# A change to a kernel

A Trainium2 kernel in Tile. Each change is traced through the code before it is run; then its result is given, and at the end why.

## The inputs

From the reference program:

~~~python
D_MODEL = 1024
BATCH = 1
SEQ = 256
DEPTH = 2
GRID_W = 64
CTX_LEN = 256
EPS = 1e-6
F32 = jnp.float32
D_MIX = D_MODEL
N_MIXERS = 4
D_GROUP = D_MIX // N_MIXERS
HY_ORDER = 2
HY_HEADS = 4
HY_SHORT = 3
HY_EMB = 33
HY_BANDS = (HY_EMB - 1) // 2
HY_FFN = 64
HY_TARGET = 1e-2
HY_FAST_PCT = 0.3
HY_SLOW_PCT = 1.5
GM_CHUNK = 128
GM_HEADS = 4
CV_WIDTH = 31
CV_GROUPS = 4
MLA_HEADS = 4
MLA_NOPE = 64
MLA_ROPE = 32
MLA_V = 64
MLA_Q_RANK = 192
MLA_KV_RANK = 128
ROPE_BASE = 10000.0
ATTN_BLOCK = 128
N_EXPERTS = 16
N_EXPERT_GROUPS = 4
EXPERTS_PER_GROUP = N_EXPERTS // N_EXPERT_GROUPS
TOP_K = 2
GROUP_SCORE_TOPK = 2
D_EXPERT = 512
HY_COLS = (HY_ORDER + 1) * D_GROUP
GM_COLS = 2 * D_GROUP
CV_COLS = 2 * D_GROUP
MQ_COLS = MLA_Q_RANK
MKV_COLS = MLA_KV_RANK + MLA_ROPE
HY_OFF = 0
GM_OFF = HY_OFF + HY_COLS
CV_OFF = GM_OFF + GM_COLS
MQ_OFF = CV_OFF + CV_COLS
MKV_OFF = MQ_OFF + MQ_COLS
IN_COLS = MKV_OFF + MKV_COLS
kernel_name = "hybrid_hymba_flow_block"
~~~

The reference program's inputs, by name, type and shape:

~~~text
x: float32 [1, 256, 1024]
c: float32 [1, 1024]
ctx: float32 [1, 256, 1024]
c_ctx: float32 [1024]
ada_w: float32 [2, 1024, 6144]
ada_b: float32 [2, 6144]
norm1_g: float32 [2, 1024]
norm2_g: float32 [2, 1024]
w_in: float32 [2, 1024, 2144]
hy_short_w: float32 [2, 3, 768]
hy_short_b: float32 [2, 768]
hy_f_w1: float32 [2, 33, 64]
hy_f_b1: float32 [2, 64]
hy_f_freq: float32 [2, 64]
hy_f_w2: float32 [2, 64, 64]
hy_f_b2: float32 [2, 64]
hy_f_w3: float32 [2, 64, 1024]
hy_bias: float32 [2, 2, 256]
gm_ln_g: float32 [2, 256]
gm_ln_b: float32 [2, 256]
gm_ws: float32 [2, 4, 128, 128]
gm_bs: float32 [2, 4, 128]
cv_dw_w: float32 [2, 31, 256]
cv_dw_b: float32 [2, 256]
cv_ln_g: float32 [2, 256]
cv_ln_b: float32 [2, 256]
mla_qa_norm: float32 [2, 192]
w_uq: float32 [2, 192, 384]
mla_kva_norm: float32 [2, 128]
w_ukv: float32 [2, 128, 512]
mix_norm_g: float32 [2, 1024]
w_out: float32 [2, 1024, 1024]
w_router: float32 [1024, 16]
router_bias: float32 [16]
exp_w_gate: float32 [2, 16, 1024, 512]
exp_w_up: float32 [2, 16, 1024, 512]
exp_w_down: float32 [2, 16, 512, 1024]
final_norm_g: float32 [1024]
~~~

## The kernel

This version passes the check below. Parts that the changes do not touch are left out, as marked.

~~~python
import math
from contextlib import ExitStack
import numpy as np
import concourse.bass as bass
import concourse.tile as tile
from concourse import mybir
from concourse._compat import with_exitstack
F32 = mybir.dt.float32
F32R = mybir.dt.float32r
I32 = mybir.dt.int32
AF = mybir.ActivationFunctionType
OP = mybir.AluOpType
AX = mybir.AxisListType
ET = mybir.EngineType
PSUM = bass.MemoryType.PSUM
DRAM = bass.MemoryType.DRAM
D = 1024
L = 256
NE = 16
EPS = 1e-6
# ... lines 21 to 31 stand in the diff
TWO_PI_LO = 2.0 * math.pi - 6.28125
MAGIC = 12582912.0
# ... lines 34 to 38 left out
    at, out = 0, {}
    for name, n in parts:
        out[name] = (at, n)
        at += n
    return out, at
# ... lines 44 to 50 stand in the diff
PAR, NPAR = _offsets([
    ("hsw", 18), ("hsb", 6), ("hyb", 4), ("cvw", 62), ("cvb", 2), ("cvg", 2), ("cvl", 2),
# ... lines 53 to 55 left out
FPAR, NFPAR = _offsets([("fq", 1), ("b1", 1), ("b2", 1), ("w1", 64), ("w2", 64), ("pad", 125), ("zt", 256),
                        ("w3", 1024)])
MISC, NMISC = _offsets([("ct", 256), ("n1g", 16), ("n2g", 16), ("adab", 192), ("wr", 256), ("rb", 16)])
# ... lines 59 to 67 left out
    def run(self, until=None):
        while self.tasks and until not in self.events:
# ... lines 70 to 96 left out
def hybrid_block_kernel(ctx: ExitStack, tc: tile.TileContext, xin, const, fconst, par, fpar, misc, fng,
                        ada, win, wout, exps, out, dump=None, upto=99):
    nc = tc.nc
    P = 128
    kc = ctx.enter_context(tc.tile_pool(name="kc", bufs=1))
    ring = ctx.enter_context(tc.tile_pool(name="ring", bufs=1))
    psp = ctx.enter_context(tc.tile_pool(name="psp", bufs=1, space=PSUM))
    drp = ctx.enter_context(tc.tile_pool(name="drp", bufs=1, space=DRAM))
    def right(name, bufs=1):
        return tc.tile_pool(name=name, bufs=bufs, side="right")
    def bank(tag="tp"):
        return psp.tile([P, 512], F32, name="b_" + tag, tag=tag, bufs=BANKS[tag])
    class Ring:
        def __init__(self, pool, size, tag):
            self.pool, self.size, self.tag, self.users = pool, size, tag, []
    class Stream:
# ... lines 113 to 134 left out
        def take(self, *spec):
            assert self.plan[self.taken] == spec, (self.plan[self.taken], spec)
            self.taken += 1
            return self.held.pop(self.taken - 1)
        def done(self, n=1):
            self.done_ += n
            self.pump()
# ... lines 142 to 149 left out
    main = Stream(Ring(ring, RING, "w"))
# ... lines 151 to 158 left out
    def mm(out_, lhsT, rhs, **kw):
# ... lines 160 to 162 left out
        cols = lhsT.shape[1]
        tiles = (4 if cols <= 32 else 2 if cols <= 64 else 1) if "tile_position" in kw else 1
# ... lines 165 to 167 left out
            loom.spent += max(n / 2400.0, 0.06)
        nc.tensor.matmul(out_, lhsT=lhsT, rhs=rhs, **kw)
# ... lines 170 to 178 stand in the diff
        ctx_wide.close()
    ctx_wide = ExitStack()
    cst = kc.tile([P, NCONST], F32, name="cst")
    msc = kc.tile([P, NMISC], F32, name="msc")
    def C(name, a=0, b=None):
        at, n = CONST[name]
        return cst[:, at + a:at + (n if b is None else b)]
    def MS(name, a=0, b=None):
        at, n = MISC[name]
        return msc[:, at + a:at + (n if b is None else b)]
    ident = C("ident")
    ones = C("ones")
    mT = [kc.tile([P, 6, 8, 2], F32, name=f"mT{l}") for l in range(2)]
    half = kc.tile([P, 1], F32, name="half")
    nc.gpsimd.memset(half, -0.5)
    def inv_sqrt(pool, src, n, tag):
        r = pool.tile([P] + list(src.shape[1:]), F32, name=tag)
        nc.vector.tensor_scalar(r, src, 1.0 / n, EPS, op0=OP.mult, op1=OP.add)
        nc.gpsimd.tensor_tensor(r, r, half.to_broadcast(list(r.shape)) if len(r.shape) == 2 else
                                half[:, None, :].to_broadcast(list(r.shape)), op=OP.pow)
        return r
    rr = {"n": 0}
    def copy(dst, src):
        rr["n"] += 1
        if rr["n"] % 2:
            nc.scalar.activation(dst, src, AF.Copy)
# ... lines 205 to 210 stand in the diff
        b = bank("md")
        for k in range(8):
            g = k % 4
            mm(b[32 * g:32 * g + 32, :L], lhsT=sT[:, k, :], rhs=w[:, k * L:(k + 1) * L],
               start=(k < 4), stop=(k >= 4), tile_position=(0, 32 * g))
        mods.done()
        r = rowp.tile([P, L], F32, name="rows")
# ... lines 218 to 222 left out
        at = l * 96 + a * 4
# ... lines 224 to 230 left out
    def mod_rest():
        yield "h"
        for l, cols in ((0, ada_rest), (1, ada_first + ada_rest)):
            for a in cols:
                yield from mod_cols(l, a)
                yield 2.5
    def bcast(v, h, c):
        b = bank("ob")
        for q in range(4):
            nc.tensor.matmul(b[:, q * P:(q + 1) * P], lhsT=v[:, 4 * h + q, c:c + 1].to_broadcast([P, P]), rhs=ident,
# ... lines 241 to 247 stand in the diff
    def spectra(l, slot, KS):
        fs, w3 = fcs[f"fs{l}"], fcs[f"w3{l}"]
        def sine(src, b0):
            a = slot("sna")
            n = a[:64, L:]
            a = a[:64, :L]
            nc.vector.tensor_scalar(a, src, fs[:64, b0:b0 + 1], fs[:64, 0:1], op0=OP.add, op1=OP.mult)
            nc.vector.tensor_scalar(n, a, 1.0 / (2.0 * math.pi), MAGIC, op0=OP.mult, op1=OP.add)
# ... lines 256 to 270 left out
        ks = [slot("ks").rearrange("p (o c) -> p o c", o=2) for _ in range(2)]
# ... lines 272 to 325 left out
    def mix(l):
        T = 4 if l == 0 else 2
        N = T * P
        S = N // L
        with ExitStack() as mctx:
# ... lines 331 to 336 left out
            def slot(name):
                return sl.tile([P, 512], F32, name=name, tag="sl")
# ... lines 339 to 347 left out
            if l == 0:
                for t in range(4):
                    xres[t] = xp.tile([P, D], F32, name=f"x{t}")
# ... lines 351 to 371 left out
                q.dma_start(xres[2], xin[2])
                q.dma_start(xres[3], xin[3])
                mods.pump()
                nc.scalar.activation(sT.rearrange("p k m -> p (k m)"), MS("ct"), AF.Silu)
                loom.add(mod_first(), 0)
                loom.add(spectra(0, slot, KS), 1)
# ... lines 378 to 383 stand in the diff
                loom.add(late_loads(), 0)
            else:
# ... lines 386 to 391 left out
            def norm():
                ss = sm.tile([P, 4, 2], F32, name="ss", bufs=1)
                for t in range(4):
                    if l == 0:
                        yield ("at", T_X[t])
                    src = [xres[t][:, h * 512:(h + 1) * 512] for h in range(2)]
# ... lines 398 to 402 left out
                    dst = [slot("xs") for _ in range(2)]
# ... lines 404 to 412 left out
                for i in range(4):
                    if l == 0:
                        yield f"mod{4 + i}"
                    bs_ = []
# ... lines 417 to 447 left out
            def split(src, n=D):
                wh = wp.tile([P, D], F32R, name="wh", tag="wh")
                wl = wp.tile([P, D], F32R, name="wl", tag="wl")
                nc.scalar.activation(wh[:, :n], src, AF.Copy)
                nc.gpsimd.tensor_tensor(wl[:, :n], src, wh[:, :n].bitcast(F32), op=OP.subtract)
                return wh, wl
            def mm3(dst, lhs, rhs, first, last, shared=False):
                for i, (a, b_) in enumerate(((0, 0), (1, 0), (0, 1))):
                    mm(dst, lhsT=lhs[a], rhs=rhs[b_], start=first and i == 0, stop=last and i == 2,
                       skip_group_check=shared)
# ... lines 458 to 793 left out
                        st = sm.tile([P, 6], F32, name="st")
# ... lines 795 to 847 left out
            yh = hp.tile([P, 8, 512], F32R, name="yh", tag="hh")
            yl = hp.tile([P, 8, 512], F32R, name="yl", tag="hl")
            for k in ORDER:
                y = ys32[k]
# ... lines 852 to 947 stand in the diff
            V.tensor_tensor(n1, s4[:, :, :, 0], s4[:, :, :, 1], op=OP.min)
            V.tensor_tensor(m2, s4[:, :, :, 2], s4[:, :, :, 3], op=OP.max)
# ... lines 950 to 956 left out
            def first_max(dst, vals, weights, n):
                V.tensor_reduce(red, vals, axis=AX.X, op=OP.max)
                V.tensor_tensor(dst, vals, red.to_broadcast([P, T, n]), op=OP.is_equal)
                V.tensor_tensor(dst, dst, weights[:, None, :].to_broadcast([P, T, n]), op=OP.mult)
                V.tensor_reduce(red, dst, axis=AX.X, op=OP.max)
                V.tensor_tensor(dst, dst, red.to_broadcast([P, T, n]), op=OP.is_equal)
            mg = rt("mg", 4)
            first_max(mg, gs, C("wg"), 4)
            V.tensor_scalar(mg, mg, 1.0, 1e30, op0=OP.subtract, op1=OP.mult)
            V.tensor_tensor(s4, s4, mg[:, :, :, None].to_broadcast([P, T, 4, 4]), op=OP.add)
            oh = [rt("oh1", 16), rt("oh2", 16)]
# ... lines 968 to 1052 stand in the diff
                aT = ew.tile([P, 4, 64], F32, name="aTe", tag="aTe")
                copy(aT.rearrange("p f s -> p (f s)"), b[:, :256])
                b = bank("sc")
                for f in range(4):
                    for j in range(2):
# ... lines 1058 to 1147 stand in the diff
    close_wide()
    with tc.tile_pool(name="fin", bufs=2) as fp:
        fg = fp.tile([P, D], F32, name="fg", bufs=1)
        nc.scalar.dma_start(fg, bass.AP(tensor=fng.tensor, offset=fng.offset, ap=[[0, P], [1, D]]))
        ss = fp.tile([P, 2], F32, name="ssf", bufs=1)
        for t in range(2):
            o = fp.tile([P, D], F32, name="of")
# ... lines 1155 to 1158 left out
def _constants():
    c = np.zeros((128, NCONST), np.float32)
    fc = np.zeros((128, NFCONST), np.float32)
    def put(name, a):
        a = np.asarray(a)
        dst, (at, n) = (c, CONST[name]) if name in CONST else (fc, FCONST[name])
        dst[:a.shape[0], at:at + n] = a.reshape(a.shape[0], -1)
# ... lines 1166 to 1195 left out
    put("cosq", np.tile(cq, (4, 1)))
    put("sinq", np.tile(sq, (4, 1)))
# ... lines 1198 to 1200 left out
    put("ktab", kt)
# ... lines 1202 to 1204 left out
    put("dec", decay.reshape(2, 128, L).transpose(1, 0, 2))
    w = (2.0 * math.pi * np.arange(L, dtype=np.float32) / L).astype(np.float32)
    f = np.linspace(1e-4, 15, 16, dtype=np.float32)
# ... lines 1208 to 1213 stand in the diff
    put("gsel", (p[:, None] // 64) == np.arange(2)[None, :])
    put("wg", np.tile(4 - np.arange(4), (128, 1)))
    put("we", np.tile(16 - np.arange(16), (128, 1)))
    return c, fc, zt
def _pack(i):
# ... lines 1219 to 1224 left out
    for l in range(2):
        def put(name, v):
            at, n = PAR[name]
            par[l, :v.shape[0], at:at + n] = v.reshape(v.shape[0], -1)
        def cols(v):
# ... lines 1230 to 1237 left out
        at = PAR["qa"][0]
# ... lines 1239 to 1244 left out
        put("glg", np.tile(f["gm_ln_g"][l], (128, 1)))
# ... lines 1246 to 1250 left out
        at = PAR["uq"][0]
# ... lines 1252 to 1267 left out
    wr = np.zeros((128, 8, 32), np.float32)
    wr[:, :, :16] = f["w_router"].reshape(8, 128, 16).transpose(1, 0, 2)
    def putm(name, v):
        at, n = MISC[name]
# ... lines 1272 to 1274 left out
    putm("rb", np.tile(f["router_bias"], (128, 1)))
# ... lines 1276 to 1295 left out
    for n, at in (("exp_w_gate", 0), ("exp_w_up", 512)):
# ... lines 1297 to 1302 left out
def kernel(**inputs):
# ... lines 1304 to 1310 left out
    for name in _INS:
        v = packed[name]
        arrays[f"in_{name}_dram"] = v
        args.append(nc.dram_tensor(f"in_{name}_dram", v.shape, _mybir.dt.from_np(v.dtype), kind="ExternalInput").ap())
    args.append(nc.dram_tensor("out_0_dram", (1, L, D), F32, kind="ExternalOutput").ap())
# ... lines 1316 to 1319 left out
~~~

## The check

Each version is built for the chip and then run in the instruction-level simulator with its race detector on. The run must end, and the outputs must be finite and agree with the reference within bounds. A version can fail by a data race, a semaphore race, a deadlock, NaN or inf, wrong values, a read of memory that it has not written, or a refusal by the build. The simulator fills memory that was never written with NaN and refuses most reads of bytes that still belong to an earlier tile. Tile gives a tile its slot at its first write; tiles of one tag take their slots in the order in which the code first writes them, while other ready work may be reordered; a deadlock over slots is found when the kernel is built. The race detector takes semaphore waits and drains, with what follows from them, as order. Queue order serves between TensorE's matmuls and transposes, except in the row-tile case below; on another engine it does not order a compute instruction's write after an earlier compute instruction's read, whatever the distance. It also counts as data races, when nothing orders them, two engines on one PSUM bank and 32-partition quadrant, reads included; two matmuls from different row tiles of one tiling mode into one bank and quadrant; and two Pool instructions in which different Q7 cores both read or both write the same 16 partitions, the cores being counted from each operand's start partition. A wait on an engine's compute instruction covers its earlier compute instructions. Most reads of SBUF or PSUM bytes last written under another tensor's name are refused, padding included.

## Change 1, to the kernel above

~~~diff
--- before.py
+++ after.py
@@ -21,11 +21,11 @@
 CH = 2048
 RING = 2
 ARING = 3
-WIDE = 5
+WIDE, WIDER = (3, 3), (4, 4)
 BANKS = {"tp": 1, "md": 1, "pj": 2, "sc": 2, "ob": 2}
 ORDER = (0, 1, 6, 7, 4, 5, 2, 3)
 MANUAL = {ET.PE}
-SLOTS = (26, 26)
+SLOTS = (24, 24)
 BLK = 64
 QSCALE = 1.0 / math.sqrt(96.0)
 TWO_PI_HI = 6.28125
@@ -44,7 +44,7 @@
 CONST, NCONST = _offsets([
     ("ident", 128), ("ones", 128), ("sel", 2), ("df", 1024), ("upper", 128), ("gblk", 128), ("rep", 128),
     ("di", 1024), ("cosq", 256), ("sinq", 256), ("ktab", 512),
-    ("iota", 128), ("tid", 4), ("stk", 16), ("wg", 4), ("we", 16), ("gsel", 2),
+    ("iota", 128), ("iota2", 256), ("tid", 4), ("stk", 16), ("wg", 4), ("we", 16), ("gsel", 2),
 ])
 NFIRST, NLATE = CONST["df"][0], CONST["upper"][0]
 FCONST, NFCONST = _offsets([("kx0", 256), ("ki0", 256), ("dec", 512)])
@@ -170,9 +170,10 @@
     def transpose(out_, in_, idn):
         loom.spent += 0.215
         nc.tensor.transpose(out_, in_, idn)
-    def open_wide(name):
-        main.rings += [Ring(ctx_wide.enter_context(tc.tile_pool(name=name, bufs=WIDE)), WIDE, "w"),
-                       Ring(ring, ARING, "m")]
+    def open_wide(name, size, mods_too=True):
+        main.rings.append(Ring(ctx_wide.enter_context(tc.tile_pool(name=name, bufs=size)), size, "w"))
+        if mods_too:
+            main.rings.append(Ring(ring, ARING, "m"))
         main.pump()
     def close_wide():
         del main.rings[1:]
@@ -205,6 +206,7 @@
         else:
             nc.vector.tensor_copy(dst, src)
     rowp = ctx.enter_context(tc.tile_pool(name="rowp", bufs=2))
+    rp = ctx.enter_context(tc.tile_pool(name="rp", bufs=1))
     def mod_cols(l, a):
         v, i = divmod(a, 4)
         w = mods.take("ada", l, a)
@@ -241,7 +243,7 @@
                              start=True, stop=True)
         return b
     hbuf = drp.tile([512, D], F32, name="hbuf")
-    ybuf = [drp.tile([1024, D], F32, name=f"ybuf{l}") for l in range(2)]
+    ybuf = drp.tile([1024, D], F32, name="ybuf")
     kbuf = drp.tile([P, 5, 512], F32, name="kbuf")
     xres = {}
     fcs = {}
@@ -378,6 +380,10 @@
                 loom.add(spectra(1, slot, [slot("KT") for _ in range(5)]), 2)
                 def late_loads():
                     yield ("at", 33.0)
+                    zero = slot("zero")
+                    nc.gpsimd.memset(zero, 0.0)
+                    nc.gpsimd.dma_start(ybuf.rearrange("(p r) (a d) -> p (r a) d", p=P, d=512),
+                                        zero[:, None, :].to_broadcast([P, 16, 512]))
                     main.pump()
                     nc.sync.dma_start(pr, par[l])
                     nc.sync.dma_start(cst[:, NLATE:], const[:, NLATE:])
@@ -852,96 +858,118 @@
                 nc.scalar.activation(yh[:, k, :N], y[:, :N], AF.Copy)
                 nc.vector.tensor_tensor(yl[:, k, :N], y[:, :N], yh[:, k, :N].bitcast(F32), op=OP.subtract)
             vctx.close()
-            open_wide(f"wide{l}")
-            sb = mctx.enter_context(right(f"sb{l}"))
-            g1 = [sb.tile([P, D], F32, name=f"g1{c}") for c in range(S)]
+            hx = None
+            if l:
+                hp2 = ctx_wide.enter_context(tc.tile_pool(name="hx", bufs=1))
+                hx = [hp2.tile([P, T, D], F32R, name=n) for n in ("hxh", "hxl")]
+            open_wide(f"wide{l}", WIDE[l])
             with tc.manual_schedule(engines={ET.PE}):
-                for q in range(4):
-                    w = main.take("wout", l, q)
-                    bs_ = [bank(("pj", "sc")[q % 2]) for _ in range(T // 2)]
-                    pieces = [split(w[:, kh * D:(kh + 1) * D]) for kh in range(2)]
-                    for j, kk in enumerate(ORDER):
-                        wh, wl = pieces[kk // 4]
-                        ks = slice((kk % 4) * L, (kk % 4 + 1) * L)
-                        for t in range(T):
-                            ts_ = slice(t * P, (t + 1) * P)
-                            mm3(bs_[t // 2][:, (t % 2) * L:(t % 2 + 1) * L], (yh[:, kk, ts_], yl[:, kk, ts_]),
-                                (wh[:, ks], wl[:, ks]), j == 0 and t % 2 == 0, j == 7 and t % 2 == 1, True)
-                    main.done()
-                    if q == 0:
-                        for c in range(S):
-                            for h in range(2):
-                                copy(g1[c][:, h * 512:(h + 1) * 512], bcast(mT[l][:, 2], h, c))
-                    qs = slice(q * L, (q + 1) * L)
+                return project(l, T, S, yh, yl, split, mm3, hx)
+    def project(l, T, S, yh, yl, split, mm3, hx):
+        N = T * P
+        V = nc.vector
+        with ExitStack() as pctx:
+            sb = pctx.enter_context(right(f"sb{l}"))
+            ar = sb.tile([P, 8, 2], F32, name="ar")
+            V.scalar_tensor_tensor(ar, mT[l][:, 4], 1.0,
+                                   MS("n2g", l * 8, l * 8 + 8)[:, :, None].to_broadcast([P, 8, 2]),
+                                   op0=OP.add, op1=OP.mult)
+            wr = MS("wr").rearrange("p (k e) -> p k e", e=32)
+            wra = sb.tile([P, S, 8, 32], F32, name="wra")
+            sw = sb.tile([P, S, 16], F32, name="sw")
+            b = bank()
+            for c in range(S):
+                V.tensor_tensor(wra[:, c], wr, ar[:, :, c:c + 1].to_broadcast([P, 8, 32]), op=OP.mult)
+                for k in range(8):
+                    nc.tensor.matmul(b[:, c * 16:(c + 1) * 16], lhsT=mT[l][:, 3, k, c:c + 1].to_broadcast([P, P]),
+                                     rhs=wr[:, k, :16], start=(k == 0), stop=(k == 7))
+            V.tensor_copy(sw.rearrange("p c e -> p (c e)"), b[:, :16 * S])
+            a2, s2 = [[sb.tile([P, D], F32, name=f"{n}{c}") for c in range(S)] for n in ("a2", "s2")]
+            ssq = sb.tile([P, T, 4], F32, name="ssq")
+            lg = bank("md")
+            def after(q, bs_, g1):
+                qs = slice(q * L, (q + 1) * L)
+                for t in range(T):
+                    o = sb.tile([P, L], F32, name="o", bufs=3)
+                    V.tensor_mul(o, bs_[t // 2][:, (t % 2) * L:(t % 2 + 1) * L], g1[:, t // 2])
+                    (nc.gpsimd if t % 2 else V).tensor_tensor(xres[t][:, qs], xres[t][:, qs], o, op=OP.add)
+                    nc.scalar.activation(sb.tile([P, L], F32, name="junk", bufs=2), xres[t][:, qs], AF.Square,
+                                         accum_out=ssq[:, t, q:q + 1])
+                for j in range(2):
+                    k = 2 * q + j
+                    b = bank("ob")
                     for t in range(T):
-                        o = sb.tile([P, L], F32, name="o", bufs=3)
-                        nc.vector.tensor_mul(o, bs_[t // 2][:, (t % 2) * L:(t % 2 + 1) * L], g1[t // 2][:, qs])
-                        nc.gpsimd.tensor_tensor(xres[t][:, qs], xres[t][:, qs], o, op=OP.add)
+                        nc.tensor.transpose(b[:, t * P:(t + 1) * P], xres[t][:, k * P:(k + 1) * P], ident)
+                    hk = sb.tile([P, N], F32, name="hk", bufs=2)
+                    copy(hk, b[:, :N])
+                    g = 32 * (k % 4)
+                    for c in range(S):
+                        cs = slice(c * L, (c + 1) * L)
+                        nc.tensor.matmul(lg[g:g + 32, cs], lhsT=wra[:, c, k, :], rhs=hk[:, cs],
+                                         start=(k < 4 and c == 0), stop=(k >= 4 and c == S - 1), tile_position=(0, g),
+                                         skip_group_check=True)
+            late = None
+            for q in range(4):
+                w = main.take("wout", l, q)
+                bs_ = [bank(("pj", "sc")[q % 2]) for _ in range(T // 2)]
+                g1 = sb.tile([P, S, L], F32, name="g1", bufs=2)
+                b = bank()
+                for c in range(S):
+                    for j in range(2):
+                        at = c * L + j * P
+                        nc.tensor.matmul(b[:, at:at + P], lhsT=mT[l][:, 2, 2 * q + j, c:c + 1].to_broadcast([P, P]),
+                                         rhs=ident, start=True, stop=True)
+                copy(g1.rearrange("p c d -> p (c d)"), b[:, :S * L])
+                pieces = [split(w[:, kh * D:(kh + 1) * D]) for kh in range(2)]
+                for j, kk in enumerate(ORDER):
+                    wh, wl = pieces[kk // 4]
+                    ks = slice((kk % 4) * L, (kk % 4 + 1) * L)
+                    for t in range(T):
+                        ts_ = slice(t * P, (t + 1) * P)
+                        mm3(bs_[t // 2][:, (t % 2) * L:(t % 2 + 1) * L], (yh[:, kk, ts_], yl[:, kk, ts_]),
+                            (wh[:, ks], wl[:, ks]), j == 0 and t % 2 == 0, j == 7 and t % 2 == 1, True)
+                main.done()
+                if late:
+                    after(*late)
+                late = q, bs_, g1
+                if q < 2:
+                    for c in range(S):
+                        copy(a2[c][:, q * 512:(q + 1) * 512], bcast(ar, q, c))
+                        copy(s2[c][:, q * 512:(q + 1) * 512], bcast(mT[l][:, 3], q, c))
+            after(*late)
             if dump is not None:
                 for t in range(T):
                     dump(f"xmid{l}_{t}", xres[t])
-    sT = kc.tile([P, 8, 32], F32, name="sT")
-    xp = ctx.enter_context(tc.tile_pool(name="xp", bufs=1))
-    def moe(l):
-        T = 4 if l == 0 else 2
-        N = T * P
-        S = N // L
-        NTOK = N
-        with ExitStack() as mctx:
-            ep = mctx.enter_context(right(f"ep{l}"))
-            ew = mctx.enter_context(right(f"ew{l}", 2))
-            G = [ep.tile([P, D], F32, name=f"G{i}") for i in range(3)]
-            Y = [ep.tile([P, D], F32, name=f"Y{i}") for i in range(2)]
-            for g in G + Y:
-                nc.gpsimd.memset(g, 0.0)
-            ar = ep.tile([P, 8, 2], F32, name="ar")
-            nc.vector.scalar_tensor_tensor(ar, mT[l][:, 4], 1.0,
-                                           MS("n2g", l * 8, l * 8 + 8)[:, :, None].to_broadcast([P, 8, 2]),
-                                           op0=OP.add, op1=OP.mult)
-            ss = ep.tile([P, T], F32, name="ss2")
-            lg = bank("pj")
-            hs_ = []
-            with ExitStack() as nctx:
-                npool = nctx.enter_context(right(f"np{l}"))
-                for c in range(S):
-                    a2 = npool.tile([P, D], F32, name="a2")
-                    s2 = npool.tile([P, D], F32, name="s2")
-                    for h in range(2):
-                        copy(a2[:, h * 512:(h + 1) * 512], bcast(ar, h, c))
-                        copy(s2[:, h * 512:(h + 1) * 512], bcast(mT[l][:, 3], h, c))
-                    for t in range(2 * c, 2 * c + 2):
-                        h = npool.tile([P, D], F32, name="hf", bufs=4)
-                        nc.scalar.activation(h, xres[t], AF.Square, accum_out=ss[:, t:t + 1])
-                        r = inv_sqrt(ew, ss[:, t:t + 1], D, "r2")
-                        nc.vector.scalar_tensor_tensor(h, xres[t], r, a2, op0=OP.mult, op1=OP.mult)
-                        nc.vector.tensor_add(h, h, s2)
-                        nc.scalar.dma_start(hbuf[t * P:(t + 1) * P, :], h)
-                        hs_.append(h)
-                        if dump is not None:
-                            dump(f"hf{l}_{t}", h)
-                for k in range(8):
-                    b = bank()
-                    for t in range(T):
-                        nc.tensor.transpose(b[:, t * P:(t + 1) * P], hs_[t][:, k * P:(k + 1) * P], ident)
-                    hk = npool.tile([P, N], F32, name="hk", bufs=3)
-                    copy(hk, b[:, :N])
-                    g = k % 4
-                    nc.tensor.matmul(lg[32 * g:32 * g + 32, :N], lhsT=MS("wr", k * 32, (k + 1) * 32), rhs=hk,
-                                     start=(k < 4), stop=(k >= 4), tile_position=(0, 32 * g))
-                lgs = npool.tile([P, N], F32, name="lgs")
-                nc.vector.tensor_copy(lgs, lg[:, :N])
-                b = bank()
-                for t in range(T):
-                    nc.tensor.matmul(b[:, t * 16:(t + 1) * 16], lhsT=lgs[:, t * P:(t + 1) * P], rhs=C("stk"),
-                                     start=True, stop=True)
-                sc = ep.tile([P, T, 16], F32, name="sc")
-                nc.scalar.activation(sc.rearrange("p t e -> p (t e)"), b[:, :T * 16], AF.Sigmoid)
             def rt(name, *shape):
-                return ep.tile([P, T] + list(shape), F32, name=name)
-            V = nc.vector
-            rb = MS("rb")
+                return rp.tile([P, 4] + list(shape), F32, name=name, tag=name)[:, :T]
+            ss = rt("ss2")
+            V.tensor_reduce(ss, ssq, axis=AX.X, op=OP.add)
+            r2 = inv_sqrt(sb, ss, D, "r2")
+            lgs = sb.tile([P, N], F32, name="lgs")
+            V.tensor_copy(lgs, lg[:, :N])
+            b = bank()
+            for t in range(T):
+                nc.tensor.matmul(b[:, t * 16:(t + 1) * 16], lhsT=lgs[:, t * P:(t + 1) * P], rhs=C("stk"),
+                                 start=True, stop=True)
+            sc = rt("sc", 16)
+            for t in range(T):
+                V.scalar_tensor_tensor(sc[:, t], b[:, t * 16:(t + 1) * 16], r2[:, t:t + 1], sw[:, t // 2],
+                                       op0=OP.mult, op1=OP.add)
+            nc.scalar.activation(sc, sc, AF.Sigmoid)
+            for t in range(T):
+                h = sb.tile([P, D], F32, name="hf", bufs=2)
+                nc.scalar.activation(h, xres[t], AF.Copy, scale=r2[:, t:t + 1])
+                nc.gpsimd.tensor_tensor(h, h, a2[t // 2], op=OP.mult)
+                nc.gpsimd.tensor_tensor(h, h, s2[t // 2], op=OP.add)
+                if hx:
+                    nc.scalar.activation(hx[0][:, t], h, AF.Copy)
+                    nc.gpsimd.tensor_tensor(hx[1][:, t], h, hx[0][:, t].bitcast(F32), op=OP.subtract)
+                else:
+                    nc.scalar.dma_start(hbuf[t * P:(t + 1) * P, :], h)
+                if dump is not None:
+                    dump(f"hf{l}_{t}", h)
             sel = rt("sel", 16)
-            V.tensor_tensor(sel, sc, rb[:, None, :].to_broadcast([P, T, 16]), op=OP.add)
+            V.tensor_tensor(sel, sc, MS("rb")[:, None, :].to_broadcast([P, T, 16]), op=OP.add)
             s4 = sel.rearrange("p t (g e) -> p t g e", e=4)
             m1, n1, m2, n2_, gs = rt("m1", 4), rt("n1", 4), rt("m2", 4), rt("n2", 4), rt("gs", 4)
             V.tensor_tensor(m1, s4[:, :, :, 0], s4[:, :, :, 1], op=OP.max)
@@ -968,85 +996,158 @@
             first_max(oh[0], sel, C("we"), 16)
             V.scalar_tensor_tensor(sel, oh[0], -1e30, sel, op0=OP.mult, op1=OP.add)
             first_max(oh[1], sel, C("we"), 16)
+            M = rt("M", 16)
+            V.tensor_tensor(M, oh[0], oh[1], op=OP.add)
+            b = bank()
+            Mf = M.rearrange("p t e -> p (t e)")
+            nc.tensor.matmul(b[:, :T * 16], lhsT=C("upper"), rhs=Mf, start=True, stop=False)
+            for d in range(1, T):
+                nc.tensor.matmul(b[:, d * 16:T * 16], lhsT=ones, rhs=Mf[:, :(T - d) * 16], start=False,
+                                 stop=(d == T - 1))
+            b2 = bank("ob")
+            for t in range(T):
+                nc.tensor.matmul(b2[:, :16], lhsT=ones, rhs=M[:, t], start=(t == 0), stop=(t == T - 1))
+            pos = rt("pos", 16)
+            V.tensor_copy(pos.rearrange("p t e -> p (t e)"), b[:, :T * 16])
+            cnt = rp.tile([P, 16], I32, name="cnt", tag="cnt")
+            V.tensor_copy(cnt, b2[:, :16])
+            tmp = rt("tmp", 16)
+            pk = rt("pk", 2)
+            rk = []
+            tid = C("tid")[:, :T]
+            idx = rp.tile([P, 48], I32, name="idx", tag="idx")
+            for k in range(2):
+                r = rt(f"rk{k}", 3, 16)
+                V.tensor_tensor(r[:, :, 0], oh[k], tid[:, :, None].to_broadcast([P, T, 16]), op=OP.mult)
+                V.scalar_tensor_tensor(r[:, :, 1], oh[k], float(k * N), r[:, :, 0], op0=OP.mult, op1=OP.add)
+                V.tensor_tensor(tmp, oh[k], pos, op=OP.mult)
+                V.tensor_reduce(pk[:, :, k:k + 1], tmp, axis=AX.X, op=OP.add)
+                rk.append(r)
+            if l == 0:
+                b = bank()
+                for t in range(T):
+                    for k in range(2):
+                        q = sb.tile([P, P], F32, name="q1h", bufs=3)
+                        V.tensor_scalar(q, C("iota"), pk[:, t, k:k + 1], None, op0=OP.is_equal)
+                        nc.tensor.matmul(b[:, :32], lhsT=q, rhs=rk[k][:, t, :2].rearrange("p a e -> p (a e)"),
+                                         start=(t == 0 and k == 0), stop=(t == T - 1 and k == 1))
+                to_index(idx[:, :32], b[:, :32], P, 32, sb)
+                V.tensor_copy(idx[:BLK, 32:], idx[BLK:, 16:32])
             gw = rt("gw", 2)
-            pk = rt("pk", 2)
-            tmp = rt("tmp", 16)
             for k in range(2):
                 V.tensor_tensor(tmp, oh[k], sc, op=OP.mult)
                 V.tensor_reduce(gw[:, :, k:k + 1], tmp, axis=AX.X, op=OP.add)
             V.tensor_tensor(red, gw[:, :, 0:1], gw[:, :, 1:2], op=OP.add)
             V.reciprocal(red, red)
             V.tensor_tensor(gw, gw, red.to_broadcast([P, T, 2]), op=OP.mult)
-            M = rt("M", 16)
-            V.tensor_tensor(M, oh[0], oh[1], op=OP.add)
-            Mf = M.rearrange("p t e -> p (t e)")
+            for k in range(2):
+                V.tensor_tensor(rk[k][:, :, 2], oh[k], gw[:, :, k:k + 1].to_broadcast([P, T, 16]), op=OP.mult)
+            gc = rp.tile([P, 2, 16], F32, name="gc", tag="gc")
             b = bank()
-            nc.tensor.matmul(b[:, :T * 16], lhsT=C("upper"), rhs=Mf, start=True, stop=False)
-            for d in range(1, T):
-                nc.tensor.matmul(b[:, d * 16:T * 16], lhsT=ones, rhs=Mf[:, :(T - d) * 16], start=False,
-                                 stop=(d == T - 1))
-            pos = rt("pos", 16)
-            V.tensor_copy(pos.rearrange("p t e -> p (t e)"), b[:, :T * 16])
-            b = bank()
-            for t in range(T):
-                nc.tensor.matmul(b[:, :16], lhsT=ones, rhs=M[:, t], start=(t == 0), stop=(t == T - 1))
-            cnt = ep.tile([P, 16], I32, name="cnt")
-            V.tensor_copy(cnt, b[:, :16])
-            rk = []
-            tid = C("tid")[:, :T]
-            for k in range(2):
-                V.tensor_tensor(tmp, oh[k], pos, op=OP.mult)
-                V.tensor_reduce(pk[:, :, k:k + 1], tmp, axis=AX.X, op=OP.add)
-                r = rt(f"rk{k}", 2, 16)
-                V.tensor_tensor(r[:, :, 0], oh[k], tid[:, :, None].to_broadcast([P, T, 16]), op=OP.mult)
-                V.scalar_tensor_tensor(r[:, :, 1], oh[k], float(k * NTOK), r[:, :, 0], op0=OP.mult, op1=OP.add)
-                rk.append(r)
-            def to_index(dst, src, n, w, pool):
-                e = pool.tile([P, w], F32, name="ixe")
-                V.tensor_scalar(e[:n], src, 0.0, 1e6, op0=OP.is_equal, op1=OP.mult)
-                V.scalar_tensor_tensor(dst, src, -1.0, e[:n], op0=OP.add, op1=OP.add)
-            b = bank()
-            for t in range(T):
-                for k in range(2):
-                    q = ew.tile([P, P], F32, name="q1h", tag="q1h")
-                    V.tensor_scalar(q, C("iota"), pk[:, t, k:k + 1], None, op0=OP.is_equal)
-                    nc.tensor.matmul(b[:, :32], lhsT=q, rhs=rk[k][:, t].rearrange("p a e -> p (a e)"),
-                                     start=(t == 0 and k == 0), stop=(t == T - 1 and k == 1))
-            idx = ep.tile([P, 32], I32, name="idx")
-            to_index(idx, b[:, :32], P, 32, ew)
+            for m in range(2):
+                for t in range(T):
+                    for k in range(2):
+                        q = sb.tile([P, P], F32, name="q1h", bufs=3)
+                        V.tensor_scalar(q, C("iota2", m * P, (m + 1) * P), pk[:, t, k:k + 1], None, op0=OP.is_equal)
+                        nc.tensor.matmul(b[:, m * 16:(m + 1) * 16], lhsT=q, rhs=rk[k][:, t, 2],
+                                         start=(t == 0 and k == 0), stop=(t == T - 1 and k == 1))
+            V.tensor_copy(gc.rearrange("p m e -> p (m e)"), b[:, :32])
+            pd = rt("pd", 16)
+            V.tensor_scalar(pd, M, 1.0, 1e6, op0=OP.subtract, op1=OP.mult)
+            V.tensor_tensor(pd, pd, pos, op=OP.add)
+            V.tensor_tensor(pos, oh[0], oh[1], op=OP.add)
             if dump is not None:
                 dump(f"sc{l}", sc.rearrange("p t e -> p (t e)"))
                 dump(f"gw{l}", gw.rearrange("p t e -> p (t e)"))
                 dump(f"M{l}", Mf)
-            hE = {}
+        return dict(cnt=cnt, idx=idx, gc=gc, pd=pd, pk=pk, rk=rk, hx=hx)
+    def to_index(dst, src, n, w, pool):
+        e = pool.tile([P, w], F32, name="ixe")
+        nc.vector.tensor_scalar(e[:n], src, 0.0, 1e6, op0=OP.is_equal, op1=OP.mult)
+        nc.vector.scalar_tensor_tensor(dst, src, -1.0, e[:n], op0=OP.add, op1=OP.add)
+    sT = kc.tile([P, 8, 32], F32, name="sT")
+    xp = ctx.enter_context(tc.tile_pool(name="xp", bufs=1))
+    def moe(l, cnt, idx, gc, pd, pk, rk, hx):
+        T = 4 if l == 0 else 2
+        N = T * P
+        S = N // L
+        V = nc.vector
+        with ExitStack() as mctx:
+            ep = mctx.enter_context(right(f"ep{l}"))
+            ew = mctx.enter_context(right(f"ew{l}", 2))
+            if l == 0:
+                G = [ep.tile([P, D], F32, name=f"G{i}") for i in range(4)]
+                Y = [ep.tile([BLK, D], F32, name=f"Y{i}") for i in range(3)]
+                for g in G:
+                    nc.gpsimd.memset(g, 0.0)
             def gather(e):
                 nc.gpsimd.indirect_dma_start(out=G[e % 3], out_offset=None, in_=hbuf[:, :],
                                              in_offset=bass.IndirectOffsetOnAxis(ap=idx[:, e:e + 1], axis=0),
-                                             bounds_check=NTOK - 1, oob_is_err=False)
-            def prep(e):
-                h = ew.tile([P, 8, P], F32, name="hE", tag="hE")
-                for j in range(2):
-                    b = bank()
-                    for k in range(4):
-                        nc.tensor.transpose(b[:, k * P:(k + 1) * P], G[e % 3][:, (4 * j + k) * P:(4 * j + k + 1) * P], ident)
-                    copy(h[:, 4 * j:4 * j + 4].rearrange("p k s -> p (k s)"), b)
-                hE[e] = h
-            def mm_in(w, h, s0):
+                                             bounds_check=N - 1, oob_is_err=False)
+            if l == 0:
+                gather(0)
+                gather(1)
+            open_wide(f"wider{l}", WIDER[l], False)
+            if l == 0:
+                g2 = [ep.tile([P, D], F32, name=f"g2{c}") for c in range(S)]
+                for c in range(S):
+                    for h in range(2):
+                        copy(g2[c][:, h * 512:(h + 1) * 512], bcast(mT[l][:, 5], h, c))
+            else:
+                g2f = ep.tile([P, 512], F32, name="g2f")
+                b = bank("ob")
+                for h in range(2):
+                    for q in range(4):
+                        nc.tensor.matmul(b[64 * h:64 * h + 64, q * P:(q + 1) * P],
+                                         lhsT=mT[l][:, 5, 4 * h + q, 0:1].to_broadcast([P, 64]), rhs=ident,
+                                         start=True, stop=True, tile_position=(0, 64 * h))
+                V.tensor_copy(g2f, b)
+            def onehot(e, cols):
+                qs = []
+                for t in range(T):
+                    q = ew.tile([P, P], F32R if l else F32, name=f"oh{t}", tag=f"oh{t}")
+                    V.tensor_scalar(q, cols, pd[:, t, e:e + 1], None, op0=OP.is_equal)
+                    qs.append(q)
+                return qs
+            def to_slots(h, b):
+                copy(h.rearrange("p k s -> p (k s)"), b)
+            def fetch(oh):
+                h = ew.tile([P, 8, BLK], F32, name="hE", tag="hE")
+                b = bank("ob")
+                for k in range(8):
+                    for t in range(T):
+                        for i in range(2):
+                            nc.tensor.matmul(b[:, k * BLK:(k + 1) * BLK], lhsT=hx[i][:, t, k * P:(k + 1) * P],
+                                             rhs=oh[t][:, :BLK], start=(t == 0 and i == 0),
+                                             stop=(t == T - 1 and i == 1))
+                to_slots(h, b)
+                return h
+            def turn(g, s0, n, tag="hE"):
+                h = ew.tile([P, 8, n], F32, name=tag, tag=tag, bufs=2 if tag == "hE" else 1)
+                step = 512 // n
+                for j in range(0, 8, step):
+                    b = bank("ob")
+                    for k in range(step):
+                        nc.tensor.transpose(b[:, k * n:(k + 1) * n], g[s0:s0 + n, (j + k) * P:(j + k + 1) * P],
+                                            ident[s0:s0 + n, s0:s0 + n])
+                    to_slots(h[:, j:j + step], b)
+                return h
+            def mm_in(w, h, s0=0):
                 b = bank("pj")
                 for k in range(8):
-                    ww = w[k // 2]
                     for j in range(2):
                         at = (k % 2) * D + j * 512
-                        nc.tensor.matmul(b[64 * j:64 * j + 64], lhsT=h[:, k, s0:s0 + BLK], rhs=ww[:, at:at + 512],
+                        nc.tensor.matmul(b[64 * j:64 * j + 64], lhsT=h[:, k, s0:s0 + BLK],
+                                         rhs=w[k // 2][:, at:at + 512],
                                          start=(k == 0), stop=(k == 7), tile_position=(0, 64 * j))
                 return b
-            def act(b):
+            def act(b, gate):
                 sg = ew.tile([P, 512], F32, name="sgl", tag="sgl")
                 nc.scalar.activation(sg[64:], b[:64], AF.Silu)
                 a = ew.tile([P, 512], F32, name="am", tag="am")
-                nc.vector.tensor_mul(a[64:], sg[64:], b[64:])
+                V.scalar_tensor_tensor(a[64:], sg[64:], gate[64:], b[64:], op0=OP.mult, op1=OP.mult)
                 return a
-            def mm_out(w, a, ydst):
+            def mm_out(w, a):
                 b = bank()
                 for f in range(4):
                     nc.tensor.transpose(b[:, f * 64:(f + 1) * 64], a[64:, f * P:(f + 1) * P], ident[64:, 64:])
@@ -1058,90 +1159,139 @@
                         at = (f % 2) * D + j * 512
                         nc.tensor.matmul(b[64 * j:64 * j + 64], lhsT=aT[:, f, :], rhs=w[4 + f // 2][:, at:at + 512],
                                          start=(f == 0), stop=(f == 3), tile_position=(0, 64 * j))
-                nc.scalar.activation(ydst[:, :512], b[:64], AF.Copy)
-                nc.vector.tensor_copy(ydst[:, 512:], b[64:])
-            def scatter(e):
-                nc.gpsimd.indirect_dma_start(out=ybuf[l][:2 * NTOK, :],
-                                             out_offset=bass.IndirectOffsetOnAxis(ap=idx[:, 16 + e:17 + e], axis=0),
-                                             in_=Y[e % 2], in_offset=None,
-                                             bounds_check=2 * NTOK - 1, oob_is_err=False)
-            def overflow(e, w, cv):
+                return b
+            def rows(b, y):
+                nc.scalar.activation(y[:, :512], b[:64], AF.Copy)
+                V.tensor_copy(y[:, 512:], b[64:])
+            def scatter(y, ix):
+                nc.gpsimd.indirect_dma_start(out=ybuf[:2 * N, :],
+                                             out_offset=bass.IndirectOffsetOnAxis(ap=ix, axis=0),
+                                             in_=y, in_offset=None, bounds_check=2 * N - 1, oob_is_err=False)
+            def spread(oh, tag="ohT"):
+                tag = tag if l else "ohT"
+                b = bank("md")
+                for t in range(T):
+                    nc.tensor.transpose(b[:, t * P:(t + 1) * P], oh[t].bitcast(F32), ident)
+                o = ew.tile([P, N], F32R, name=tag, tag=tag, bufs=1 if l == 0 or tag == "ohT1" else 2)
+                nc.scalar.activation(o, b[:, :N], AF.Copy)
+                return o
+            def combine(b, ohT):
+                yf = ew.tile([P, 512], F32, name="yf", tag="am")
+                if l:
+                    V.tensor_mul(yf, b, g2f)
+                else:
+                    V.tensor_copy(yf, b)
+                st = ew.tile([P, D], F32R, name="st", tag="go", bufs=1)
+                for h in range(2):
+                    a, o = slice(64 * h, 64 * h + 64), slice(64 - 64 * h, 128 - 64 * h)
+                    cs = slice(h * 512, (h + 1) * 512)
+                    nc.scalar.activation(st[a, cs], yf[a], AF.Copy)
+                    V.tensor_tensor(st[o, cs], yf[a], st[a, cs].bitcast(F32), op=OP.subtract)
+                for h in range(2):
+                    cs = slice(h * 512, (h + 1) * 512)
+                    for t in range(T):
+                        b = bank("ob")
+                        nc.tensor.matmul(b, lhsT=ohT[:, t * P:(t + 1) * P], rhs=st[:, cs], start=True, stop=True)
+                        if l:
+                            V.tensor_tensor(xres[t][:, cs], b, xres[t][:, cs], op=OP.add)
+                        else:
+                            o = ew.tile([P, 512], F32, name="go2", tag="sgl")
+                            V.tensor_mul(o, b, g2[t // 2][:, cs])
+                            nc.gpsimd.tensor_tensor(xres[t][:, cs], xres[t][:, cs], o, op=OP.add)
+            def overflow(e, w, cv, local):
                 off = ew.tile([P, 1], F32, name="off", tag="off")
                 V.memset(off, float(P))
                 with tc.For_i(P, cv, BLK):
-                    pd = ew.tile([P, T, 2], F32, name="pd", tag="pd")
-                    V.tensor_scalar(pd, pk, off, None, op0=OP.subtract)
+                    cols = ew.tile([P, P], F32, name="cols", tag="cols", bufs=1)
+                    V.tensor_scalar(cols, C("iota2", 0, P), off, None, op0=OP.add)
                     b = bank()
                     for t in range(T):
                         for k in range(2):
                             q = ew.tile([P, P], F32, name="q1h", tag="q1h")
-                            V.tensor_scalar(q[:, :BLK], C("iota", 0, BLK), pd[:, t, k:k + 1], None, op0=OP.is_equal)
-                            nc.tensor.matmul(b[:BLK, :2], lhsT=q[:, :BLK], rhs=rk[k][:, t, :, e],
+                            V.tensor_scalar(q, cols, pk[:, t, k:k + 1], None, op0=OP.is_equal)
+                            nc.tensor.matmul(b[:, :3], lhsT=q, rhs=rk[k][:, t, :, e],
                                              start=(t == 0 and k == 0), stop=(t == T - 1 and k == 1))
-                    ix = ew.tile([BLK, 2], I32, name="ixo", tag="ixo")
-                    to_index(ix, b[:BLK, :2], BLK, 2, ew)
-                    g = ew.tile([BLK, D], F32, name="go", tag="go", bufs=1)
-                    nc.gpsimd.memset(g, 0.0)
-                    nc.gpsimd.indirect_dma_start(out=g, out_offset=None, in_=hbuf[:, :],
-                                                 in_offset=bass.IndirectOffsetOnAxis(ap=ix[:, 0:1], axis=0),
-                                                 bounds_check=NTOK - 1, oob_is_err=False)
-                    h = ew.tile([P, 8, BLK], F32, name="hO", tag="hO", bufs=1)
-                    b = bank()
-                    for k in range(8):
-                        nc.tensor.transpose(b[:, k * BLK:(k + 1) * BLK], g[:, k * P:(k + 1) * P], ident[:BLK, :BLK])
-                    copy(h, b.rearrange("p (k s) -> p k s", s=BLK))
-                    a = act(mm_in(w, h, 0))
-                    yo = ew.tile([BLK, D], F32, name="yo", tag="go", bufs=1)
-                    mm_out(w, a, yo)
-                    nc.gpsimd.indirect_dma_start(out=ybuf[l][:2 * NTOK, :],
-                                                 out_offset=bass.IndirectOffsetOnAxis(ap=ix[:, 1:2], axis=0),
-                                                 in_=yo, in_offset=None,
-                                                 bounds_check=2 * NTOK - 1, oob_is_err=False)
+                    gate = ew.tile([P, 1], F32, name="gate", tag="gate")
+                    V.tensor_copy(gate, b[:, 2:3])
+                    if local:
+                        oh = onehot(e, cols)
+                        ohT = spread(oh, "ohT1")
+                    if l:
+                        h = fetch(oh)
+                    else:
+                        ix = ew.tile([BLK, 2], I32, name="ixo", tag="ixo")
+                        to_index(ix, b[:BLK, :2], BLK, 2, ew)
+                        g = ew.tile([BLK, D], F32, name="go", tag="go", bufs=1)
+                        nc.gpsimd.memset(g, 0.0)
+                        nc.gpsimd.indirect_dma_start(out=g, out_offset=None, in_=hbuf[:, :],
+                                                     in_offset=bass.IndirectOffsetOnAxis(ap=ix[:, 0:1], axis=0),
+                                                     bounds_check=N - 1, oob_is_err=False)
+                        h = turn(g, 0, BLK, "hO")
+                    b = mm_out(w, act(mm_in(w, h), gate))
+                    if local:
+                        combine(b, ohT)
+                    else:
+                        yo = ew.tile([BLK, D], F32, name="yo", tag="go", bufs=1)
+                        rows(b, yo)
+                        scatter(yo, ix[:, 1:2])
                     V.tensor_scalar(off, off, float(BLK), None, op0=OP.add)
-            gather(0)
-            gather(1)
-            prep(0)
+            def collect():
+                for t in range(T):
+                    ys = [G[(2 * t + k) % 4] for k in range(2)]
+                    for k in range(2):
+                        nc.sync.dma_start(ys[k], ybuf[k * N + t * P:k * N + (t + 1) * P, :])
+                    V.tensor_add(ys[0], ys[0], ys[1])
+                    V.tensor_mul(ys[0], ys[0], g2[t // 2])
+                    V.tensor_add(xres[t], xres[t], ys[0])
+            def prep(e):
+                local = l or e == NE - 1
+                oh = onehot(e, C("iota2", 0, P)) if local else None
+                return (fetch(oh) if l else turn(G[e % 3], 0, P)), spread(oh) if local else None
+            ready = prep(0)
             for e in range(NE):
-                if e + 2 < NE:
+                local = l or e == NE - 1
+                if l == 0 and e + 2 < NE:
                     gather(e + 2)
                 w = [main.take("exp", l, 6 * e + q) for q in range(6)]
-                a = act(mm_in(w, hE[e], 0))
+                hE, ohT = ready
+                a = act(mm_in(w, hE), gc[:, 0, e:e + 1])
                 if e + 1 < NE:
-                    prep(e + 1)
-                mm_out(w, a, Y[e % 2][:BLK])
+                    ready = prep(e + 1)
+                b = mm_out(w, a)
+                if local:
+                    if l == 0:
+                        collect()
+                    combine(b, ohT)
+                else:
+                    rows(b, Y[e % 2])
+                    scatter(Y[e % 2], idx[:BLK, 16 + e:17 + e])
                 engs = [ET.PE, ET.DVE, ET.Activation, ET.Pool, ET.SP]
-                cv = nc.values_load(cnt[0:1, e:e + 1], engines=engs, min_val=0, max_val=NTOK)
+                cv = nc.values_load(cnt[0:1, e:e + 1], engines=engs, min_val=0, max_val=N)
                 with tc.If(cv > BLK):
-                    mm_out(w, act(mm_in(w, hE[e], BLK)), Y[e % 2][BLK:])
+                    if local:
+                        oh = onehot(e, C("iota2", P, 2 * P))
+                        ohT = spread(oh, "ohT1")
+                    h, s0 = (fetch(oh), 0) if l else (hE, BLK)
+                    b = mm_out(w, act(mm_in(w, h, s0), gc[:, 1, e:e + 1]))
+                    if local:
+                        combine(b, ohT)
+                    else:
+                        rows(b, Y[2])
+                        scatter(Y[2], idx[:BLK, 32 + e:33 + e])
                     with tc.If(cv > P):
-                        overflow(e, w, cv)
-                scatter(e)
+                        overflow(e, w, cv, local)
                 main.done(6)
-            for c in range(S):
-                g2 = [ew.tile([P, 512], F32, name=f"g2{h}", tag=f"g2{h}", bufs=1) for h in range(2)]
-                for h in range(2):
-                    copy(g2[h], bcast(mT[l][:, 5], h, c))
-                for t in range(2 * c, 2 * c + 2):
-                    y0 = ew.tile([P, D], F32, name="y0", tag="hE")
-                    y1 = ew.tile([P, D], F32, name="y1", tag="go", bufs=1)
-                    nc.sync.dma_start(y0, ybuf[l][t * P:(t + 1) * P, :])
-                    nc.sync.dma_start(y1, ybuf[l][NTOK + t * P:NTOK + (t + 1) * P, :])
-                    V.tensor_scalar(y0, y0, gw[:, t, 0:1], None, op0=OP.mult)
-                    V.scalar_tensor_tensor(y0, y1, gw[:, t, 1:2], y0, op0=OP.mult, op1=OP.add)
-                    for h in range(2):
-                        hs = slice(h * 512, (h + 1) * 512)
-                        V.tensor_mul(y0[:, hs], y0[:, hs], g2[h])
-                    nc.gpsimd.tensor_tensor(xres[t], xres[t], y0, op=OP.add)
-                    if dump is not None:
-                        dump(f"x{l}_{t}", xres[t])
-    mix(0)
+            if dump is not None:
+                for t in range(T):
+                    dump(f"x{l}_{t}", xres[t])
+    routed = mix(0)
     if upto > 2:
-        moe(0)
+        moe(0, **routed)
         close_wide()
     if upto > 3:
-        mix(1)
+        routed = mix(1)
     if upto > 4:
-        moe(1)
+        moe(1, **routed)
     if upto <= 4:
         ctx_wide.close()
         return
@@ -1208,6 +1358,7 @@
     fw = f[:, None] * w[None, :]
     zt = np.concatenate([lin[None], np.cos(fw), -np.sin(fw)])
     put("iota", np.tile(np.arange(128), (128, 1)))
+    put("iota2", np.tile(np.arange(128) % 64, (128, 2)) + 64 * (np.arange(256) >= 128))
     put("tid", np.arange(4)[None, :] * 128 + p[:, None] + 1)
     put("stk", (p[:, None] % 32) == np.arange(16)[None, :])
     put("sel", (p[:, None] % 32) == np.arange(2)[None, :])
~~~

### Trace

1. Hunks, in order.
- Constants: `WIDE, WIDER = (3, 3), (4, 4)`, `SLOTS` 24, new constant `iota2` (256 columns).
- `open_wide` takes a size and a flag; new pool `rp`; `ybuf` becomes one DRAM tile [1024, 1024].
- `late_loads`: slot `zero`, memset and DMA over `ybuf`.
- `project`: output projection, RMS sums in `ssq`, router sums in `lg` (tag `md`), `hx` for layer 1.
- Routing: `rt` tiles from `rp`, `idx` [P, 48], gates `gc`, membership `pd`.
- `moe`: `G` ×4, `Y` ×3, `fetch`, `turn`, `spread`, `combine`, `collect`; the last expert of layer 0 and all of layer 1 skip `ybuf`.
- `iota2` data; the driver passes `routed`.

2. Zero fill. `ybuf.rearrange("(p r) (a d) -> p (r a) d")` gives r=8, a=2, d=512; the row stride 1024 equals 2×512, so (r a) merges to 16 runs. The source is `zero` [P,512] broadcast to 16. All 1024 rows are written. Is it needed? Expert 15 of layer 0 is never scattered, so its rows in `collect` would otherwise be unwritten; the fill covers them. It is traced before the scatters, on the same DRAM tile, so Tile orders them.

3. Router sums. Can one group clear another in `lg`? For k=0, c=0, start is true and clears bank × quadrant 0; c=1 has start false, finds clear bits and overwrites columns 256:512. k=4 adds to both. k=1,2,3 use quadrants 1,2,3. That is the disjoint-columns idiom which the Trainium skill gives in "PSUM — Partial Sum Buffer". Algebra: the logit is r·Σx·a·w + Σs·w; `wra` holds a·w, `sw` holds Σs·w, and `r2` multiplies after the reduction. It agrees with the removed form.

4. Banks in `project`. `lg` holds the only `md` slot to the end. Does `mod_cols` also want `md`? `open_wide` hands the `m` ring over to `main` at the same place as before, which fits only with finished modulations; the loom's drain is left out. `pj`/`sc`: q=0 takes pj ×2, q=1 sc ×2, q=2 pj again. `after(0)` is traced after q=1's products, before q=2's, so pj is free. q=3 needs sc, read by `after(1)` at the end of q=2. `g1` bufs=2: q=2 needs q=0's slot, released by `after(0)`. `tp` and `ob` tiles are each copied out before the next is needed. No cycle.

5. Indices. `iota2` is 0..63,0..63,64..127,64..127. `gc[:, 0]` thus holds slot s's gate on partitions s and 64+s; `act` reads `gate[64:]` with `sg[64:]` and PSUM `b[64:]`: same start, one PSUM tensor. Block 1 uses `gc[:, 1]`, slots 64..127. `idx[:, :32]` comes from `iota` 0..127; `idx[:BLK, 32:]` copies the scatter indices of slots 64..127 down. Empty slots become 999999 and are skipped by the bounds check. `rk[:, :, 2]` is written before the `gc` products, and `rk` 0 and 1 before `idx`.

6. `pd` is (M−1)·1e6+pos: pos for members, near −1e6 otherwise. `pos` is overwritten only afterwards.

7. `combine`. For h=0, rows 0:64 of `st` hold the high part, rows 64:128 the rest; h=1 swaps. `ohT` has each slot on s and 64+s, so one product adds both parts. Inputs `yf[a]` and `st[a]` start in the same quadrant. Both operands are F32R and written as such. Every byte of `st`, `yf` and `go2` is written before it is read.

8. `fetch`: lhsT `hx[i][:, t, k·128..]`, rhs `oh[t][:, :64]`, output [128,64] at k·64. Each k's group closes before the next clears bits; the data stay. High plus low restores h. Layer 1's `idx` is never written and never read, as every expert there is local.

9. Slots in `moe`. `hE` bufs=2: hE(e) and hE(e+1) coexist. Layer 0's second block reads hE(e), still held. Layer 1's second block fetches a third `hE`, but hE(e) ended at the first `mm_in`. `ohT` in layer 1 has two slots, for e and e+1; branches use `ohT1`. In layer 0 it has one: used by `combine`, then rewritten in the If. Tag `go`: `g` ends at `turn` before `yo` or `st` begins. Nothing jams.

10. Layer 0 trips. e=0: G0 and G1 gathered, `gather(2)`, `prep(1)` turns G1. e=7: `gather(9)` fills G0 while `prep(8)` turns G2. e=14: no gather, `prep(15)` turns G0. e=15: `collect` loads G0..G3, and hE(15) is already out of G0. It reads rows k·512+t·128, up to 1023. Scatters precede it in program order and share `ybuf`. Gates were applied before the linear down projection, so a plain sum is right.

11. Overflow: `cols` = `iota2`+128 upward; three columns of `rk` give token, row and gate on duplicated partitions. `gate[64:]` is right for `act`.

12. Space in `moe(0)`, bytes per partition. Left: `cst` 4140·4=16560, `msc` 2944, `mT` 768, `half` 32, `sT` 1024, ring 40960, `rowp` 2048, `xp` 16384, `rp` about 4500, wide 24576, wider 32768: about 142560. Right: G 16384, Y 12288, g2 8192; `ew`: oh 4096, hE 8192, ohT 2048, sgl 4096, am 4096, aTe 2048, go 4096, hO 2048, cols 512, q1h 1024, small ones about 256: about 69380. Total about 211940 against about 212800. It fits by about 1 KB; hidden `rt` tiles and padding could move this. `project` adds yh/yl 32768 and the left-out `wp`, so its total cannot be formed.

13. Pool nesting: `hx`, `wide` and `wider` are entered on `ctx_wide` in order, and `sb`, `ep`, `ew` lie on the right side. `close_wide` comes after `moe(0)`.

14. `activation(h, xres[t], AF.Copy, scale=r2[:, t:t+1])` uses a [P,1] scale pointer, which ScalarE takes. GpSimd touches only SBUF.

15. Weighing. No order, index or value fault appears. The riskiest new access is `collect` reading `ybuf` rows of expert 15, closed by the `zero` DMA. The remaining risk is space, and slot order in the left-out part with 24 slots. The forecast is a pass.

Verdict before the run: it passes the check (chance of passing: 69 in 100).

### Result

The version deadlocked.

~~~text
DeadlockException: Deadlock detected!
Tile w_9955 (needed by I-9956, InstDMACopy from kernel.py::132) is waiting for a slot of tag 'm' of pool 'ring' (bufs=3); all of that tag's slots are held by w_9161, w_9163, w_9165.
Tile w_9949 (needed by I-9950, InstDMACopy from kernel.py::132) is waiting for a slot of tag 'w' (without tag= or offset=, a tile's tag is its name) of pool 'wide1' (bufs=3); all of that tag's slots are held by w_9155, w_9157, w_9159.
Tile w_10309 (needed by I-10310, InstDMACopy from kernel.py::132) is waiting for a slot of tag 'w' (without tag= or offset=, a tile's tag is its name) of pool 'ring' (bufs=2); all of that tag's slots are held by w_9263, w_9349.
Tile w_10313 (needed by I-10314, InstDMACopy from kernel.py::132) is waiting for a slot of tag 'w' (without tag= or offset=, a tile's tag is its name) of pool 'wider1' (bufs=4); all of that tag's slots are held by w_9538, w_9540, w_9542, w_9544.
Tile hE_9725 (needed by I-9715, BassTileConditionalBlock from kernel.py::1270) is waiting for a slot of tag 'hE' (without tag= or offset=, a tile's tag is its name) of pool 'ew1' (bufs=2); only 1 of that tag's slots is held (by hE_9626), but this control-flow block can't start until as many are free as its body uses.
If the tiles on a line above must be live at the same time, raise bufs= for their tag or give some of them another tag.
  line 1467, in kernel: with _tile.TileContext(nc) as tc:
~~~

## Trying a fix

The last line of the message carries the fault. I-9715, the conditional block from kernel.py::1270, is `with tc.If(cv > BLK):`. In layer 1 its body calls `fetch(oh)` once for the second block and again inside `overflow`, both with tag `hE` of pool `ew1`, bufs=2. Before the block, `ready = prep(e + 1)` has filled hE_9626, which the next pass reads, so only one slot is free while the body asks for more. Step 9 counted only the end of hE(e). The weight lines likely follow: experts 0 and 1 hold all 12 slots (2, 3, 3, 4), and `main.done(6)` comes after the block. The change's `fetch` in the branches set it off. A repair must keep branch tiles off the slots of `ready`; an own tag does so, as `ohT1` and layer 0's `hO` do.

~~~diff
--- before.py
+++ after.py
@@ -1112,6 +1112,6 @@
             def to_slots(h, b):
                 copy(h.rearrange("p k s -> p (k s)"), b)
-            def fetch(oh):
-                h = ew.tile([P, 8, BLK], F32, name="hE", tag="hE")
+            def fetch(oh, tag="hE"):
+                h = ew.tile([P, 8, BLK], F32, name=tag, tag=tag, bufs=2 if tag == "hE" else 1)
                 b = bank("ob")
                 for k in range(8):
@@ -1218,5 +1218,5 @@
                         ohT = spread(oh, "ohT1")
                     if l:
-                        h = fetch(oh)
+                        h = fetch(oh, "hO")
                     else:
                         ix = ew.tile([BLK, 2], I32, name="ixo", tag="ixo")
@@ -1272,5 +1272,5 @@
                         oh = onehot(e, C("iota2", P, 2 * P))
                         ohT = spread(oh, "ohT1")
-                    h, s0 = (fetch(oh), 0) if l else (hE, BLK)
+                    h, s0 = (fetch(oh, "hO"), 0) if l else (hE, BLK)
                     b = mm_out(w, act(mm_in(w, h, s0), gc[:, 1, e:e + 1]))
                     if local:
~~~

In the branches of layer 1 no tile of tag `hE` remains, and nothing outside them holds `hO`. Its one slot serves the second block and then the overflow in turn, since `mm_in` ends each use; layer 0 already schedules `ohT` that way at its last expert. The cost is 2048 bytes in `ew1`, where `G`, `Y` and `g2` are absent. A race or a wrong value that the deadlock hid is the larger risk, as nothing was simulated yet. Chance of passing: 70 in 100.

The patched version passed the check.

The patched version passes in the simulator and was not run on a chip. The patch cures the fault and gives up no part of the change, for 2048 more bytes in `ew1`; no other printed place needs mending. "Step 9 counted only the end of hE(e)" is wrong: it also said "hE(e) and hE(e+1) coexist". "A repair must" is too strong: a third `hE` slot would likely do. That experts 0 and 1 hold the weight slots rests partly on left-out lines.

## Why change 1 failed

The deciding rule is printed in the message: a control-flow block starts once as many slots of a tag are free as its body uses. Two `fetch` sites give a need of two; that count is inferred. The prefetched tile's reader, the next trip's `mm_in(w, hE)`, stands behind the block, so waiting frees nothing. Before the change the branch filled no `hE`: it read `hE[e]` at offset `BLK`, and the overflow had `hO`.

On a chip. The build stops while the instructions are being ordered, so no program exists and nothing reaches a chip.

The trace in hindsight. Step 9 went wrong: "Layer 1's second block fetches a third `hE`, but hE(e) ended at the first `mm_in`", then "Nothing jams." It counted slots as if branch tiles were placed one by one, each able to use the slot that hE(e) left. It named hE(e+1) as coexisting, but did not set the branch's whole demand against it. Step 11 went through overflow without counting its `fetch`.

An If being scheduled as one discrete unit should have prompted a total over the body, nested loop included.

Step 12 also miscounted `msc`: 256+16+16+192+256+16 is 752 columns, or 3008 bytes, not 2944. With its other entries kept, the total stays below about 212800, and the patched version builds. Step 15 looked for the slot risk in left-out code.

To carry over. When a change adds tiles inside a Tile `If`, count each tag's tiles over the whole body, nested loops included, cap the count at `bufs`, and compare it with `bufs` minus the tiles of that tag that are held across the block and not used in it. The cap is inferred from the repair, whose body has two `hO` tiles on one slot and passes. A tile prefetched before the branch counts as held if its reader has to stay behind the block, as the next trip's `mm_in(w, hE)` does here.
